# A change to a kernel

A Trainium2 kernel in raw Bass. Each change is traced through the code before it is run; then its result is given, and at the end why.

## The inputs

From the reference program:

~~~python
D_MODEL = 1024
BATCH = 1
SEQ = 256
DEPTH = 2
N_MEM = 256
HEAD_DIM = 64
MIX_WIDTH = D_MODEL
MEM_HEADS = 4
MEM_WIDTH = MEM_HEADS * HEAD_DIM
MAIN_WIDTH = MIX_WIDTH - MEM_WIDTH
SB_HEADS = MAIN_WIDTH // HEAD_DIM
CONV_WIDTH = 3
D_FF = -(-8 * D_MODEL // (3 * 256)) * 256
N_A_LAYERS = DEPTH // 2
N_B_LAYERS = DEPTH - N_A_LAYERS
BLOCK_Q = 128
EPS = 1e-6
DEPTH_2 = 1
GRID_W = 64
CTX_LEN = 256
N_MOD = 6
SGU_WIDTH = 1024
SGU_CHUNK = 128
SGU_GROUPS = 8
SGU_GROUP_DIM = SGU_WIDTH // SGU_GROUPS
GLA_HEADS = 4
GLA_KEY_DIM = D_MODEL // 2
GLA_VAL_DIM = D_MODEL
GLA_HEAD_K = GLA_KEY_DIM // GLA_HEADS
GLA_HEAD_V = GLA_VAL_DIM // GLA_HEADS
GLA_RANK = 16
GLA_GATE_NORMALIZER = 16.0
GLA_CHUNK = 64
D_FF_2 = 2816
CONV_K = 3
IN_SPLITS = (SGU_WIDTH, SGU_WIDTH, GLA_KEY_DIM, GLA_VAL_DIM, D_MODEL, D_MODEL, GLA_KEY_DIM, GLA_VAL_DIM, 2 * GLA_RANK)
D_IN = sum(IN_SPLITS)
OFF_KVG = sum(IN_SPLITS[:6])
_drawn_inputs = setup_inputs
def setup_inputs(seed=0):
    out = dict(first_inputs(seed))
    for name, value in second_inputs(seed + 1).items():
        if name != "x":
            out[name + "_2"] = value
    return out
def setup_inputs(seed=0):
    import zlib
    import numpy as np
    out = dict(_drawn_inputs(seed))
    spreads = {}
    factors = {'kv_norm': 17.176,
     'ffn_norm': 3.302,
     'mem_norm': 8.0,
     'final_norm': 2.761,
     'ctx_2': 3.027,
     'c_ctx_2': 4.365,
     'b_ada_2': 5.273,
     'sgu_ln_g_2': 26.73,
     'sgu_ln_b_2': 200.0,
     'sgu_b_2': 13.506,
     'gla_w2_2': 3.039,
     'gla_b2_2': 8.0,
     'gla_norm_g_2': 15.176,
     'ffn_conv_b_2': 64.0,
     'norm2_g_2': 5.302}
    for name, (base, spread) in spreads.items():
        noise = np.random.default_rng([zlib.crc32(name.encode()), seed]).standard_normal(out[name].shape)
        drawn = base * np.exp(spread * noise) if base else spread * noise
        out[name] = __import__('jax').numpy.asarray(drawn.astype(out[name].dtype))
    for name, factor in factors.items():
        out[name] = (out[name] * factor).astype(out[name].dtype)
    return out
~~~

## The kernel

This version passes the check below. Parts that the changes do not touch are left out, as marked.

~~~python
from contextlib import ExitStack
from itertools import chain
import numpy as np
import concourse.bass as bass
from concourse import mybir
P = 128
D = 1024
KC = D // P
T = 256
TT = T // P
FF = 2816
FC = FF // P
# ... lines 13 to 17 left out
NMOD = 48
# ... lines 19 to 21 left out
ROWS, COLS = 4, 64
# ... lines 23 to 31 left out
AX = mybir.AxisListType.X
FFN_SLOTS = 3 * FC
STAGES = [("mem_k0", 2), ("mem_v0", 2), ("a_q", 2), ("a_c", MC), ("a_u", MC), ("a_b", MC), ("w_o0", KC),
# ... lines 35 to 38 left out
          ("r", KC), ("ga", KC), ("gb", KC), ("br_a", KC), ("br_b", KC), ("w_o2", KC), ("ffn2", FFN_SLOTS)]
# ... lines 40 to 54 left out
for _n in range(N_SLOTS):
    LOADS.append(("slot", _n))
    LOADS += [("mod", _a) for _a in MODS_AFTER.get(_n, ())]
# ... lines 58 to 66 left out
def gate_slot(l, j):
    return AT[f"ffn{l}"] + (2 * j if j < 2 else 4 + 3 * (j - 2))
def up_slot(l, j):
    return gate_slot(l, j) + 1
def down_slot(l, j):
    return gate_slot(l, j + 2) + 2 if j + 2 < FC else AT[f"ffn{l}"] + FFN_SLOTS - (FC - j)
VEC_PARTS = [("mem_norm", 8), ("mix0", 8), ("mix1", 8), ("kv", 8), ("ffn0", 8), ("ffn1", 8), ("final", 8),
             ("norm1", 8), ("norm2", 8), ("final2", 8), ("conv", 3 * MC), ("b_ada", NMOD),
             ("gla_b2", 2 * GH), ("gla_g", 8), ("sgu_g", 8), ("sgu_b", 8), ("fconv", 9 * FC), ("fconv_b", FC), ("halves", 2)]
VEC_AT, VEC_N = {}, 0
for _name, _n in VEC_PARTS:
    VEC_AT[_name] = VEC_N
    VEC_N += _n
CHAINS = {
    "inverse_rms": ("quartered", "rs_ln", "rs_square", "rs"),
# ... lines 82 to 87 stand in the diff
    "decay_dve": ("decay_min", "decay", "scan", "decay_left", "kd"),
    "scores_dve": ("sc", "sc_sum"),
    "vs_dve": ("vs_stats", "vs_var", "vs_unit"),
    "x_added": ("x_add_even", "x_add"),
    "conv_dve": ("conv1", "conv2"),
    "zeroed": ("init", "cu_zero", "img_zero"),
    "modulation": ("mod_dot", "mod"),
    "spatial_dve": ("sg_bias", "sg_scaled", "sg_gated", "sg_lo"),
}
SEMAPHORE = {name: chain for chain, names in CHAINS.items() for name in names}
class Signals:
# ... lines 99 to 106 left out
    def mark(self, name, *index, by=1):
        sem = SEMAPHORE.get(name, name)
        self.count[sem] = self.count.get(sem, 0) + by
        assert (name, *index) not in self.value, (name, index)
        self.value[(name, *index)] = self.count[sem]
        return self.sem(name), by
    def past(self, name, *index):
        return self.sem(name), self.table[(name, *index)] if self.table else 1
class Pace:
    def __init__(self):
        self.at = 1
    def to(self, step):
        while self.at < step:
            self.at += 1
# ... lines 121 to 141 left out
def norm_low(tag, k):
    return ("norm_lo_dve", tag, k)
# ... lines 144 to 146 left out
def build(nc, table, stream, vec, xT, memT, ctxT, c_rows, sq_consts, masks, scan_mask, sgu_bc, sgu_wT, gla_w2, out):
    pe, act, dve, pool, sp = nc.tensor, nc.scalar, nc.vector, nc.gpsimd, nc.sync
    with ExitStack() as ctx:
        def sb(name, shape, dt=F32):
            return ctx.enter_context(nc.sbuf_tensor(name, shape, dt))
        signals = Signals(nc, ctx, table)
        mark, past = signals.mark, signals.past
        raw = [sb(f"raw{r}", [P, D]) for r in range(RAW)]
        w_hi = [sb(f"w_hi{r}", [P, D], F32R) for r in range(RING)]
        w_lo = [sb(f"w_lo{r}", [P, D], F32R) for r in range(RING)]
        X = sb("X", [P, KC, T])
        H = (sb("H_hi", [P, KC, T], F32R), sb("H_lo", [P, KC, T], F32R))
        Y = (sb("Y_hi", [P, KC, T], F32R), sb("Y_lo", [P, KC, T], F32R))
        SQ = sb("SQ", [P, KC, T])
        RS = sb("RS", [P, 2, T])
        G = [(sb(f"G_hi{i}", [P, T], F32R), sb(f"G_lo{i}", [P, T], F32R)) for i in range(2)]
        GF = sb("GF", [P, T])
        consts = sb("consts", [P, 3 * P])
        mask_sb = sb("mask_sb", [P, 3, P], U32)
        scan_m = sb("scan_m", [P, T])
        V = sb("V", [P, VEC_N])
        MOD = sb("MOD", [P, NMOD, 2])
        GS = sb("GS", [P, 3, KC])
        CROW = sb("CROW", [P, D])
        EPS_COL = sb("EPS_COL", [P, 1])[:]
        small = sb("small", [P, 64])
        W2 = sb("W2", [P, 512])
        LR = sb("LR", [P, 2, T])
        with ExitStack() as shared:
            ARENA = shared.enter_context(nc.sbuf_tensor("ARENA", [P, 24832], F32))
# ... lines 177 to 183 stand in the diff
            v = ARENA[:, at:at + n]
            if len(shape) == 1:
                return v
            names = "abc"[:len(shape)]
            return v.rearrange(f"p ({' '.join(names)}) -> p {' '.join(names)}",
                               **{names[i]: shape[i] for i in range(1, len(shape))})
        PS = ctx.enter_context(nc.psum_tensor("PS", [P, 8, 512], F32))
        IDENT, ONES, TRI = (consts[:, k * P:(k + 1) * P] for k in range(3))
        causal = mask_sb[:, 0]
        MEM = area(0, KC, T)
# ... lines 194 to 217 left out
        CKI, CKD = KI, KD
        ST = [area(at, 2 * GH, 256) for at in (16384, 18432, 12288)]
        ST_LAST = [CROW[:, k * 256:(k + 1) * 256] for k in range(GH)] + [two[:, k] for two in (LR, RS) for k in range(2)]
        SC = KD
        SCF = SC.rearrange("p d h (t c) -> p d (h t) c", t=TT)
        LA = SQ[:].rearrange("p (d h) t -> p d h t", d=2)
        KDT = SQ[:].rearrange("p c (a t) -> p (c a) t", a=2)
        RS4 = QD[:, 0]
        DEC = small[:, 32:64].rearrange("p (d h n) -> p d h n", d=2, h=GH)
        IMGS = area(0, 2, ROWS + 2, COLS + 2)
# ... lines 228 to 233 stand in the diff
            return V[:, at:at + 1]
        SH1, SC1, G1, SH2, SC2, G2 = (lambda c, b=0, k=k: MOD[:, 8 * k + c, b:b + 1] for k in range(6))
        def state(m, i):
            return ST[m][:, i] if m < GN - 1 else ST_LAST[i]
        def conv_sum(j):
            return PS[:, 2 * (j % 2), T:2 * T].rearrange("p (r c) -> p r c", r=ROWS)
        def up_product(j):
            return PS[:, 2 * (j % 2) + 1, T:2 * T]
        def in_flight(g):
            g = g % IN_FLIGHT
# ... lines 244 to 254 left out
        def sync_program():
# ... lines 256 to 258 left out
            for i, (kind, n) in enumerate(LOADS):
# ... lines 260 to 264 left out
                if (kind, n) == ("slot", 1):
                    sp.dma_start(X[:], xT).then_inc(*mark("x_in", by=16))
# ... lines 267 to 279 left out
        def pe_program():
# ... lines 281 to 295 left out
            def tall(o, h, ready=None, within=None, order=range(KC)):
                nonlocal n
                r = slot()
                for k in order:
                    if ready:
                        pe.wait_ge(*past(*ready[k]))
                    if within and k == KC - 2:
                        within()
                    w = slice(k * P, (k + 1) * P)
                    last = mm3(o, w_hi[r][:, w], w_lo[r][:, w], h[0][:, k], h[1][:, k], k == order[0], k == order[-1])
                last.then_inc(*mark("used", n))
                n += 1
            def wide(outs, h, width, part):
# ... lines 309 to 319 left out
                last.then_inc(*mark("used", n))
                n += 1
            def project(stage, count, h, release, side=None, ready=None, steps=1, order=range(KC)):
                assert n == AT[stage], (stage, n)
                for i in range(count):
                    b = bank_of(n)
                    claim(b)
                    tall(PS[:, b, 0:T], h, ready if i == 0 else None, order=order)
                    emptied[b] = [release(i)]
                    if side:
                        side.step(steps)
# ... lines 331 to 357 left out
            def residual_sum(l):
                claim(4)
                pe.wait_ge(*past("sq_sum", l, KC - 1))
                mm(PS[:, 4, 0:T], ONES, SQ[:, 0]).then_inc(*mark("sum", f"res{l}"))
                emptied[4] = [("rs", f"res{l}")]
# ... lines 363 to 412 left out
            def down(l, j):
# ... lines 414 to 423 left out
                last.then_inc(*mark("used", n))
# ... lines 425 to 629 left out
            def launch_norms():
# ... lines 631 to 637 left out
                pe.wait_ge(*past("rs", "mem0"))
# ... lines 639 to 664 left out
            project("mem_k1", 2, Y, lambda i: ("km", 1, i), side, [norm_low("mem1", k) for k in range(KC)])
            project_tokens("mem_v1", 256, Y, (0, 1), ("vm", 1), side)
            project("b_qm", 2, H, lambda i: ("qm", 1, i), None, [norm_low("mix1", k) for k in range(KC)])
# ... lines 668 to 670 left out
            kv_ready = [norm_low("kv", k) for k in range(KC)]
            for i in range(MC):
                b = bank_of(n)
                claim(b)
                tall(PS[:, b, 0:T], Y, kv_ready if i == 0 else None)
# ... lines 676 to 680 left out
            project("ctx_lr", 1, CX, lambda i: ("lr", 0), side, [norm_low("ctx", k) for k in range(KC)])
# ... lines 682 to 692 left out
            project("lr", 1, H2, lambda i: ("lr", 1), side, [norm_low("norm1", k) for k in range(KC)])
            project("k", GH, H2, lambda i: ("kb", 1, i), side)
            project("q", GH, H2, lambda i: ("qb", i), side)
            project_tokens("v0", 512, H2, (0, 1), ("vb", 1, 0), side)
            project_tokens("v1", 512, H2, (2, 3), ("vb", 1, 1), side)
            side.finish()
            side = Side(linear_attention())
            project("u", KC, H2, lambda i: ("u", i), side)
            project_tokens("vs0", 512, H2, (0, 1), ("vsb", 0), side)
            project_tokens("vs1", 512, H2, (2, 3), ("vsb", 1), side)
            project("r", KC, H2, lambda i: ("r", i), side)
            project("ga", KC, H2, lambda i: ("ga", i), side)
            project("gb", KC, H2, lambda i: ("gb", i), side)
            project("br_a", KC, Y2, lambda i: ("br_a", i), side, [("sg_lo", c // 2) for c in range(KC)])
# ... lines 707 to 723 stand in the diff
                down(2, j - 2)
            down(2, FC - 2)
            down(2, FC - 1)
            assert n == N_SLOTS
            sum_squares("out")
        def act_program():
            n = 0
            def exp_set():
                act.preload_act_table_set("natural_log_exp_and_others")
            def fill():
# ... lines 734 to 736 left out
                at = raw_of("slot", n)
                act.wait_ge(*past(f"loaded{at}", "slot", n))
                if n >= RING:
                    act.wait_ge(*past("used", n - RING))
                act.activation(w_hi[n % RING][:], raw[at][:], ACT.Copy).then_inc(*mark("hi", n))
                n += 1
            def squares(tag, src, ready, at=SQ):
                for c in range(0, KC, 2):
                    if ready:
                        act.wait_ge(*past(*ready[c // 2]))
                    act.activation(at[:, c:c + 2], src[:, c:c + 2], ACT.Square).then_inc(*mark("sq", tag, c // 2))
            def power(tag, dst, src, scale, ready):
                act.wait_ge(*past(*ready))
                act.activation(dst, src, ACT.Ln, bias=EPS_COL, scale=scale).then_inc(*mark("rs_ln", tag))
                act.wait_ge(*past("rs_ln", tag))
                act.activation(dst, dst, ACT.Exp, scale=-0.5).then_inc(*mark("rs", tag))
            def copy_quarters(tag, b=4):
                act.wait_ge(*past("quarters", tag))
                act.activation(RS_OF[tag], PS[:, b, 0:T], ACT.Copy).then_inc(*mark("quartered", tag))
            def inverse_rms(tag, b=4):
                if tag in RS_OF:
                    power(tag, RS_OF[tag], PS[:, b, 0:T], 1.0 / (32 * D), ("sum", tag))
                else:
                    power(tag, RS[:, 0], PS[:, b, 0:T], 1.0 / D, ("sum", tag))
            def norm_his(tag, dst, shift=None, via=SQ):
                for c in range(KC + 1):
                    if c:
                        k = c - 1
                        act.wait_ge(*past("norm", tag, k))
                        if shift is None:
                            act.activation(dst[0][:, k], via[:, k], ACT.Copy).then_inc(*mark("norm_hi", tag, k))
                        else:
                            act.activation(dst[0][:, k], via[:, k], ACT.Identity,
                                           bias=shift(k)).then_inc(*mark("norm_hi", tag, k))
                    yield
            def whole(task, fills=0):
                left = KC + 1 - fills
                while True:
                    left -= 1
                    if fills and -fills <= left < 0:
                        fill()
                    if next(task, "end") == "end":
                        return
# ... lines 780 to 782 left out
            def project(stage, count, evac, side=None, steps=1, then=None):
                for i in range(count):
                    evac(i, AT[stage] + i)
                    if then and i == count - 1:
                        then(i)
                    fill()
                    if then and i != count - 1:
                        then(i)
                    if side:
                        side.step(steps)
            def copied(dst, name, *index):
                def evac(i, s):
                    act.wait_ge(*past("used", s))
                    act.activation(dst[:, i], PS[:, bank_of(s), 0:T], ACT.Copy).then_inc(*mark(name, *index, i))
                return evac
            def keep_lr(s):
                def evac(i, at):
                    act.wait_ge(*past("used", at))
                    act.activation(LR[:, s], PS[:, bank_of(at), 0:T], ACT.Copy).then_inc(*mark("lr", s))
                return evac
            def left(i, s):
                pass
            def project_tokens(stage, width, dst, banks, name, index, side, steps=1):
                parts = KC * width // D
                for part in range(parts):
                    if part == parts - 1:
                        act.wait_ge(*past("used", AT[stage] + part))
                        act.activation(dst, PS[:, banks[0]:banks[1] + 1, 0:width],
                                       ACT.Copy).then_inc(*mark(name, *index))
                    fill()
                    side.step(steps)
            def memory_attention(l):
# ... lines 815 to 826 left out
                for h in range(MEMH):
# ... lines 828 to 830 left out
                    act.activation(PT[:, h], PS[:, bs[h]], ACT.Copy).then_inc(*mark("ma_pt", l, h))
                for c in range(2):
                    yield from pace.to(10 + l + c)
                    act.wait_ge(*past("ma_out", l, c))
                    act.activation(Y_MEM[l][0][:, MC + c], PS[:, 4 + c, 0:T],
                                   ACT.Copy).then_inc(*mark("ma_hi", l, c))
                yield from pace.to(12 + l)
            def residual_square(l, into=None, g=None):
                def then(i):
                    act.wait_ge(*past("added", l, i))
                    act.activation(SQ[:, i], X[:, i], ACT.Square).then_inc(*mark("res_sq", l, i))
                    if into is not None:
                        act.activation(into[0][:, i], X[:, i], ACT.Copy, scale=g(i)).then_inc(*mark("h_hi", l, i))
                return then
            def hidden(l, j):
                act.wait_ge(*past("hidden", l, j))
                if j > 1:
                    act.wait_ge(*past("used", down_slot(l, j - 2)))
                act.activation(G[j % 2][0][:], up_product(j), ACT.Copy).then_inc(*mark("g_hi", l, j))
# ... lines 850 to 853 left out
            def ffn(l, tail=None):
                for j in range(FC):
                    beside = tail if j >= FC - 6 else None
                    act.wait_ge(*past("gate", l, j))
                    act.activation(GF[:], GF[:], ACT.Silu).then_inc(*mark("silu", l, j))
# ... lines 859 to 876 left out
            def stick_group(g):
# ... lines 878 to 886 left out
                act.activation(LN[:, hs], LN[:, hs], ACT.Ln, bias=1.0).then_inc(*mark("softplus", g))
# ... lines 888 to 891 left out
            def stick_outputs():
                pace = Pace()
                for c in range(1, MC, 2):
                    yield from pace.to(14 + c)
                    act.wait_ge(*past("so", c))
                    act.activation(H[0][:, c - 1:c + 1], PS[:, 2 + c // 2].rearrange("p (c t) -> p c t", c=2),
                                   ACT.Copy).then_inc(*mark("so_hi", c // 2))
# ... lines 899 to 907 left out
            def block1_end():
# ... lines 909 to 912 left out
                act.activation(RS[:, 0], PS[:, 4, 0:T], ACT.Copy).then_inc(*mark("quartered", "final"))
# ... lines 914 to 918 left out
                act.activation(RS[:, 1], LR[:, 1], ACT.Exp, scale=-1.0).then_inc(*mark("rs_square", "final"))
                act.activation(RS[:, 0], LR[:, 1], ACT.Exp, scale=-0.5).then_inc(*mark("rs", "final"))
# ... lines 921 to 924 left out
                act.activation(RS[:, 1], RS[:, 1], ACT.Exp, scale=-0.5).then_inc(*mark("rs", "norm1"))
                yield from pace.to(8)
                yield from norm_his("norm1", H2, lambda c: SH1(c))
            def log_decays(s, tmp, pace):
                for d in range(2):
                    yield from pace.to(2 + d)
                    act.wait_ge(*past("decay_z", s, d))
                    for hh in range(GH):
                        act.activation(tmp[:, d, hh], PS[:, 4 + 2 * d + hh // 2, (hh % 2) * T:(hh % 2 + 1) * T],
                                       ACT.Abs, bias=gain("gla_b2", d * GH + hh)).then_inc(*mark("decay_abs", s, d, hh))
# ... lines 935 to 937 left out
                    act.activation(tmp[:, d], tmp[:, d], ACT.Ln, bias=1.0).then_inc(*mark("decay_ln", s, d))
# ... lines 939 to 941 left out
            def transposed_kd(s, pace, steps):
                for d in range(2):
                    yield from pace.to(steps[d])
                    act.wait_ge(*past("kd_turned", s, d))
                    act.activation(KDT[:, 8 * d:8 * d + 8],
                                   PS[:, 4 + 2 * d:6 + 2 * d].rearrange("p b (i t) -> p (b i) t", i=4),
                                   ACT.Copy).then_inc(*mark("kdt", s, d))
            def context_states():
# ... lines 950 to 955 left out
                for i in range(2):
                    yield from pace.to(16 + i)
                    act.wait_ge(*past("ctx_state", i))
                    act.activation(ST[0][:, 4 * i:4 * i + 4],
                                   PS[:, 4 + 2 * i:6 + 2 * i].rearrange("p b (i v) -> p (b i) v", i=2),
                                   ACT.Copy).then_inc(*mark("st0", i))
# ... lines 962 to 973 left out
            def spatial_high(c):
                act.wait_ge(*past("sg_gated", c // 2))
                act.activation(Y2[0][:, c - 1:c + 1], UB[:, c - 1:c + 1], ACT.Copy).then_inc(*mark("sg_hi", c // 2))
# ... lines 977 to 1021 left out
            def ob_split(hh):
                act.wait_ge(*past("ob", hh))
                act.activation(H2[0][:, 2 * hh:2 * hh + 2], SQ[:, 2 * hh:2 * hh + 2],
                               ACT.Copy).then_inc(*mark("ob_hi", hh))
            exp_set()
            act.wait_ge(*past("vec_in"))
            for half in range(2):
                act.wait_ge(*past(f"mem_half{half}"))
                for k in range(4 * half, 4 * half + 4):
                    act.activation(Y[0][:, k], MEM[:, k], ACT.Copy,
                                   scale=gain("mem_norm", k)).then_inc(*mark("norm_hi", "mem0", k))
# ... lines 1033 to 1048 left out
            act.wait_ge(*past("used", AT["mem_v0"] + 1))
# ... lines 1050 to 1054 left out
            def conv_first(i):
                act.wait_ge(*past("cu", i))
                act.activation(CV[:, i], CU[:, i, 0:T], ACT.Copy,
                               scale=gain("conv", i)).then_inc(*mark("conv0", i))
            def gated_hi(i):
                act.wait_ge(*past("gated", i))
                act.activation(Y[0][:, i], CV[:, i], ACT.Copy).then_inc(*mark("gated_hi", i))
# ... lines 1062 to 1073 left out
            def mix1_norm():
# ... lines 1075 to 1078 left out
                yield from norm_his("mix1", H)
# ... lines 1080 to 1082 left out
            side = Side(norm_his("kv", Y))
# ... lines 1084 to 1102 left out
            project("w_o1", KC, left, then=residual_square(1, H2, lambda c: gain("ffn1", c)))
# ... lines 1104 to 1118 left out
            side.finish()
            side = Side(linear_attention())
            project("u", KC, copied(UB, "u"), side)
            project_tokens("vs0", 512, VSB[:, :, 0:512], (0, 1), "vsb", (0,), side)
            project_tokens("vs1", 512, VSB[:, :, 512:1024], (2, 3), "vsb", (1,), side)
            project("r", KC, copied(RB, "r"), side)
            project("ga", KC, copied(GA, "ga"), side)
            project("gb", KC, copied(GB, "gb"), side)
            project("br_a", KC, left, side)
            side.finish()
            def merged_hi(i):
# ... lines 1130 to 1146 stand in the diff
                if j:
                    act.wait_ge(*past("hidden", 2, j - 1))
                act.activation(GF[:], PS[:, 2 * (j % 2), T:2 * T], ACT.Gelu).then_inc(*mark("gelu", j))
            for j in range(FC):
                conv_gate(j)
                if j:
                    conv_value(j - 1)
                fill()
                fill()
                if j:
                    hidden(2, j - 1)
                if j > 1:
                    fill()
            conv_value(FC - 1)
            fill()
            hidden(2, FC - 1)
            fill()
            exp_set()
            squares("out", X, [("x_add", 2, c) for c in range(KC // 2)])
            copy_quarters("out")
            inverse_rms("out")
        def dve_program():
            n = 0
            def fill():
                nonlocal n
                if n < N_SLOTS and lo_by(n) == "lo_dve":
                    dve.wait_ge(*past("hi", n))
                    dve.tensor_tensor(w_lo[n % RING][:], raw[raw_of("slot", n)][:], w_hi[n % RING][:],
                                      ALU.subtract).then_inc(*mark("lo_dve", n))
# ... lines 1176 to 1178 left out
            def modulation(a):
                at = raw_of("mod", a)
                dve.wait_ge(*past(f"loaded{at}", "mod", a))
# ... lines 1182 to 1184 left out
                if a < CTX_MODS:
                    if a:
                        dve.wait_ge(*past("mod_dot", a - 1, 1))
                    dve.scalar_tensor_tensor(SQ[:, 0:4].rearrange("p c t -> p (c t)"), raw[at][:], 1.0, CTX_ROW,
                                             ALU.mult, ALU.mult,
                                             accum_out=MOD[:, a, 1:2]).then_inc(*mark("mod_dot", a, 1))
                    dve.wait_ge(*past("mod_dot", a, 1))
                dve.scalar_tensor_tensor(raw[at][:], raw[at][:], 1.0, CROW[:], ALU.mult, ALU.mult,
                                         accum_out=MOD[:, a, 0:1]).then_inc(*mark("mod_dot", a, 0))
                if a % KC == KC - 1:
                    k, both = a // KC, 2 if a < CTX_MODS else 1
                    group, at = slice(KC * k, KC * k + KC), VEC_AT["b_ada"] + KC * k
                    dve.wait_ge(*past("mod_dot", a, 0))
                    dve.tensor_tensor(MOD[:, group, 0:both], MOD[:, group, 0:both],
                                      V[:, at:at + KC].unsqueeze(2).to_broadcast([P, KC, both]),
                                      ALU.add).then_inc(*mark("mod", k))
            def norms(tag, src, g, rs, dst, shift=None, via=SQ):
                dve.wait_ge(*past("rs", rs[0]))
                for c in range(KC + 1):
                    if c < KC:
                        dve.scalar_tensor_tensor(via[:, c], src[:, c], g(c), rs[1], ALU.mult,
                                                 ALU.mult).then_inc(*mark("norm", tag, c))
                    if c:
                        k = c - 1
                        if shift is not None:
                            dve.wait_ge(*past("norm_hi", tag, k))
                            dve.scalar_tensor_tensor(dst[1][:, k], via[:, k], shift(k), dst[0][:, k], ALU.add,
                                                     ALU.subtract).then_inc(*mark("norm_lo_dve", tag, k))
                        else:
                            dve.wait_ge(*past("norm_hi", tag, k))
                            dve.tensor_tensor(dst[1][:, k], via[:, k], dst[0][:, k],
                                              ALU.subtract).then_inc(*mark("norm_lo_dve", tag, k))
                    yield
            def whole(task, fills=0):
                left = KC + 1 - fills
                while True:
                    left -= 1
                    if fills and -fills <= left < 0:
                        fill()
                    if next(task, "end") == "end":
                        return
# ... lines 1226 to 1237 left out
            def project(stage, count, evac, side=None, then=None):
                for i in range(count):
                    evac(i, AT[stage] + i)
                    if then and i == count - 1:
                        then(i)
                    fill()
                    if then and i != count - 1:
                        then(i)
                    if side:
                        side.step()
            def memory_attention(l):
# ... lines 1249 to 1269 left out
                for c in range(2):
                    yield from pace.to(10 + l + c)
                    dve.wait_ge(*past("ma_hi", l, c))
                    dve.tensor_tensor(Y_MEM[l][1][:, MC + c], PS[:, 4 + c, 0:T], Y_MEM[l][0][:, MC + c],
                                      ALU.subtract).then_inc(*mark("ma_lo", l, c))
                yield from pace.to(12 + l)
            def residual(l, scale=None):
                def evac(i, s):
                    dve.wait_ge(*past("used", s))
                    if scale is None:
                        dve.tensor_tensor(X[:, i], PS[:, bank_of(s), 0:T], X[:, i],
                                          ALU.add).then_inc(*mark("added", l, i))
                    else:
                        dve.scalar_tensor_tensor(X[:, i], PS[:, bank_of(s), 0:T], scale(i), X[:, i], ALU.mult,
                                                 ALU.add).then_inc(*mark("added", l, i))
                return evac
            def residual_low(l, into, g):
                def then(i):
                    dve.wait_ge(*past("h_hi", l, i))
                    dve.scalar_tensor_tensor(into[1][:, i], X[:, i], g(i), into[0][:, i], ALU.mult,
                                             ALU.subtract).then_inc(*mark("h_lo", l, i))
                return then
            def hidden_low(l, j):
                dve.wait_ge(*past("g_hi", l, j))
                dve.tensor_tensor(G[j % 2][1][:], up_product(j), G[j % 2][0][:],
                                  ALU.subtract).then_inc(*mark("g_lo", l, j))
            def ffn(l, tail=None):
                dve.wait_ge(*past("rs", f"res{l}"))
                for j in range(FC):
                    side = tail if j >= FC - 6 else None
                    p = j % 2
                    dve.wait_ge(*past("used", gate_slot(l, j)))
                    if j:
                        dve.wait_ge(*past("hidden", l, j - 1))
                    dve.tensor_tensor(GF[:], PS[:, 2 * p, 0:T], RS[:, 0], ALU.mult).then_inc(*mark("gate", l, j))
# ... lines 1305 to 1308 left out
                    dve.wait_ge(*past("used", up_slot(l, j)))
                    dve.wait_ge(*past("silu_rs", l, j))
                    dve.tensor_tensor(up_product(j), PS[:, 2 * p + 1, 0:T], GF[:],
                                      ALU.mult).then_inc(*mark("hidden", l, j))
# ... lines 1313 to 1326 left out
            def add_down(l, scale=None):
                dve.wait_ge(*past("used", down_slot(l, FC - 1)))
                for b in range(KC // 2):
                    two = slice(2 * b, 2 * b + 2)
                    if scale is None:
                        dve.tensor_tensor(X[:, two], PS[:, 4 + b].rearrange("p (a t) -> p a t", a=2), X[:, two],
                                          ALU.add).then_inc(*mark("x_add", l, b))
                    else:
                        dve.scalar_tensor_tensor(X[:, 2 * b], PS[:, 4 + b, 0:T], scale(2 * b), X[:, 2 * b], ALU.mult,
                                                 ALU.add).then_inc(*mark("x_add_even", l, b))
                        dve.scalar_tensor_tensor(X[:, 2 * b + 1], PS[:, 4 + b, T:2 * T], scale(2 * b + 1),
                                                 X[:, 2 * b + 1], ALU.mult,
                                                 ALU.add).then_inc(*mark("x_add", l, b))
            def stick_group(g):
# ... lines 1341 to 1350 left out
                dve.scalar_tensor_tensor(LN[:, hs], ZS[:, hs], 0.0, LN[:, hs], ALU.max,
                                         ALU.add).then_inc(*mark("minus_log_not", g))
# ... lines 1353 to 1360 left out
                dve.scalar_tensor_tensor(ZS[:, hs], PS[:, 6:8, 0:NB], -1.0, ZS[:, hs], ALU.mult,
                                         ALU.add).then_inc(*mark("log_a", g))
# ... lines 1363 to 1369 left out
            def stick_outputs():
                pace = Pace()
                for c in range(1, MC, 2):
                    yield from pace.to(14 + c)
                    dve.wait_ge(*past("so_hi", c // 2))
                    dve.tensor_tensor(H[1][:, c - 1:c + 1], PS[:, 2 + c // 2].rearrange("p (c t) -> p c t", c=2),
                                      H[0][:, c - 1:c + 1], ALU.subtract).then_inc(*mark("so_lo", c // 2))
            def scaled_gain(i, k, b, name):
                at = VEC_AT[name]
                dve.scalar_tensor_tensor(GS[:, i], MOD[:, 8 * k:8 * k + 8, b], 1.0, V[:, at:at + 8], ALU.add,
                                         ALU.mult).then_inc(*mark("gs", i))
# ... lines 1381 to 1388 left out
            def context_norm():
                dve.wait_ge(*past("mod", 1))
                scaled_gain(0, 1, 1, "norm1")
                scaled_gain(1, 1, 0, "norm1")
                dve.wait_ge(*past("gs", 1))
                f = VEC_AT["final"]
                dve.tensor_tensor(GS[:, 1], GS[:, 1], V[:, f:f + KC], ALU.mult).then_inc(*mark("gs_final"))
# ... lines 1396 to 1405 left out
            def block1_end():
# ... lines 1407 to 1411 left out
                dve.tensor_tensor(RS[:, 1], PS[:, 5, 0:T], RS[:, 1], ALU.mult).then_inc(*mark("norm_square"))
                dve.wait_ge(*past("rs", "norm1"))
                dve.tensor_tensor(RS[:, 1], RS[:, 0], RS[:, 1], ALU.mult).then_inc(*mark("rs_both"))
# ... lines 1415 to 1426 left out
            def log_decays(s, tmp, pace, steps):
# ... lines 1428 to 1435 left out
                for d in range(2):
# ... lines 1437 to 1442 left out
                    for hh in range(GH):
# ... lines 1444 to 1447 left out
                        dve.tensor_tensor_scan(dst, first, src, 0.0, ALU.mult,
                                               ALU.add).then_inc(*mark("scan", s, d, hh))
# ... lines 1450 to 1456 left out
            def context_states():
# ... lines 1458 to 1463 left out
                for c in range(KC):
                    dve.scalar_tensor_tensor(SB[:, c], PS[:, 4 + c // 4, (c % 4) * P:(c % 4 + 1) * P], gain("sgu_b", c),
                                             SB[:, c], ALU.mult, ALU.add).then_inc(*mark("sg_bias", c))
                for d in range(2):
# ... lines 1468 to 1470 left out
                    dve.tensor_tensor(CKD[:, d], LA[:, d, :, e:e + 1].to_broadcast([P, GH, T]), LA[:, d],
                                      ALU.subtract).then_inc(*mark("decay_left", 0, d))
# ... lines 1473 to 1485 left out
            def vs_units():
                mv = small[:, 24:28].rearrange("p (t a) -> p t a", t=2)
                dve.wait_ge(*past("rs", "sgu"))
# ... lines 1489 to 1491 left out
            def spatial_gated(c):
                two = slice(c - 1, c + 1)
                dve.wait_ge(*past("sg", c // 2))
                for k in range(2):
                    v = PS[:, 3, k * T:(k + 1) * T].rearrange("p (t q) -> p t q", t=TT)
                    dve.scalar_tensor_tensor(v, v, gain("sgu_g", c - 1 + k),
                                             SB[:, c - 1 + k].unsqueeze(1).to_broadcast([P, TT, P]), ALU.mult,
                                             ALU.add).then_inc(*mark("sg_scaled", c // 2, k))
# ... lines 1500 to 1503 left out
            def spatial_low(c):
                two = slice(c - 1, c + 1)
                dve.wait_ge(*past("sg_hi", c // 2))
                dve.tensor_tensor(Y2[1][:, two], UB[:, two], Y2[0][:, two],
                                  ALU.subtract).then_inc(*mark("sg_lo", c // 2))
            def states(step, half):
                for i in (2 * half, 2 * half + 1, GH + 2 * half, GH + 2 * half + 1):
# ... lines 1511 to 1516 left out
                    dve.scalar_tensor_tensor(state(step + 1, i), ST[step][:, i], DEC[:, d, hh, cn:cn + 1],
                                             PS[:, 4 + i // 2, (i % 2) * 256:(i % 2 + 1) * 256], ALU.mult,
                                             ALU.add).then_inc(*mark("st", step, i))
            def kept_decay(d):
# ... lines 1521 to 1524 left out
                dve.tensor_tensor(k4, b4[:, :, e:e + 1].to_broadcast([P, GH * GN, GCH]), b4,
                                  ALU.subtract).then_inc(*mark("decay_left", 1, d))
# ... lines 1527 to 1544 left out
            def linear_attention():
# ... lines 1546 to 1577 left out
                dve.tensor_tensor(SC[:, 0], SC[:, 0], SC[:, 1], ALU.add).then_inc(*mark("sc_sum"))
# ... lines 1579 to 1602 left out
            def ob_low(hh):
                two = slice(2 * hh, 2 * hh + 2)
                dve.wait_ge(*past("ob_hi", hh))
                dve.tensor_tensor(H2[1][:, two], SQ[:, two], H2[0][:, two],
                                  ALU.subtract).then_inc(*mark("ob_lo", hh))
            dve.memset(EPS_COL, EPS).then_inc(*mark("init", 0))
            dve.wait_ge(*past("vec_in"))
            for half in range(2):
                dve.wait_ge(*past(f"mem_half{half}"))
                for k in range(4 * half, 4 * half + 4):
                    dve.wait_ge(*past("norm_hi", "mem0", k))
                    dve.scalar_tensor_tensor(Y[1][:, k], MEM[:, k], gain("mem_norm", k), Y[0][:, k], ALU.mult,
                                             ALU.subtract).then_inc(*mark("norm_lo_dve", "mem0", k))
# ... lines 1616 to 1627 left out
            dve.wait_ge(*past("rs", "mem0"))
            for i in range(2):
                dve.wait_ge(*past("used", AT["mem_k0"] + i))
# ... lines 1631 to 1636 left out
            def conv_input(i, s):
                dve.wait_ge(*past("used", s))
# ... lines 1639 to 1641 left out
            def conv_rest(i):
                dve.wait_ge(*past("conv0", i))
                dve.scalar_tensor_tensor(CV[:, i], CU[:, i, 1:T + 1], gain("conv", MC + i), CV[:, i], ALU.mult,
                                         ALU.add).then_inc(*mark("conv1", i))
                dve.wait_ge(*past("conv1", i))
                dve.scalar_tensor_tensor(CV[:, i], CU[:, i, 2:T + 2], gain("conv", 2 * MC + i), CV[:, i], ALU.mult,
                                         ALU.add).then_inc(*mark("conv2", i))
            def gate_b(i, s):
                dve.wait_ge(*past("used", s))
                dve.wait_ge(*past("conv2", i))
                dve.tensor_tensor(CV[:, i], PS[:, bank_of(s), 0:T], CV[:, i], ALU.mult).then_inc(*mark("gated", i))
            def gated_low(i):
                dve.wait_ge(*past("gated_hi", i))
                dve.tensor_tensor(Y[1][:, i], CV[:, i], Y[0][:, i], ALU.subtract).then_inc(*mark("gated_lo", i))
# ... lines 1656 to 1659 left out
            project("a_u", MC, conv_input, side, then=conv_rest)
            project("a_b", MC, gate_b, side, then=gated_low)
            side.finish()
            project("w_o0", KC, residual(0), then=residual_low(0, H, lambda c: gain("ffn0", c)))
            ffn(0, Side(memory_norm(), context_norm()))
            add_down(0)
            side = Side(nothing(2), norms("mix1", X, lambda c: gain("mix1", c), ("mix1", RS[:, 0]), H))
# ... lines 1667 to 1681 left out
            project("w_o1", KC, residual(1), then=residual_low(1, H2, lambda c: gain("ffn1", c)))
# ... lines 1683 to 1692 left out
            def branch_a(i, s):
                dve.wait_ge(*past("used", s))
# ... lines 1695 to 1697 left out
            side.finish()
            dve.wait_ge(*past("mod", 4))
            scaled_gain(2, 4, 0, "norm2")
            def branch_b(i, s):
                dve.wait_ge(*past("used", s))
                dve.wait_ge(*past("sig_b"))
                dve.tensor_tensor(GB[:, i], PS[:, bank_of(s), 0:T], GB[:, i], ALU.mult).then_inc(*mark("br_b", i))
                dve.wait_ge(*past("br_b", i))
                dve.tensor_tensor(GB[:, i], GA[:, i], GB[:, i], ALU.add).then_inc(*mark("merged", i))
            def merged_low(i):
# ... lines 1708 to 1717 stand in the diff
                    r0, c0 = t // 3, t % 3
                    if m:
                        dve.wait_ge(*past("taps", j, m - 1))
                    dve.scalar_tensor_tensor(conv_sum(j), IMGS[:, j % 2, r0:r0 + ROWS, c0:c0 + COLS],
                                             gain("fconv", j + t * FC), conv_sum(j), ALU.mult,
# ... lines 1723 to 1736 stand in the diff
                if j > 1:
                    fill()
            conv_value(FC - 1)
            fill()
            hidden_low(2, FC - 1)
            fill()
            dve.wait_ge(*past("mod", 5))
            add_down(2, lambda c: G2(c))
            dve.wait_ge(*past("rs", "out"))
            for c in range(KC):
                dve.scalar_tensor_tensor(OUT[:, c], X[:, c], gain("final2", c), RS[:, 0], ALU.mult,
                                         ALU.mult).then_inc(*mark("final", c))
        def pool_program():
            n = 0
            def fill():
                nonlocal n
                if n < N_SLOTS and lo_by(n) == "lo_pool":
                    pool.wait_ge(*past("hi", n))
                    pool.tensor_tensor(w_lo[n % RING][:], raw[raw_of("slot", n)][:], w_hi[n % RING][:],
                                       ALU.subtract).then_inc(*mark("lo_pool", n))
# ... lines 1757 to 1765 left out
            def square_sum(l, i):
# ... lines 1767 to 1769 left out
                if i:
                    pool.tensor_tensor(SQ[:, 0], SQ[:, 0], SQ[:, i], ALU.add).then_inc(*mark("sq_sum", l, i))
# ... lines 1772 to 1780 left out
            def ffn(l):
                for j in range(FC):
                    pool.wait_ge(*past("silu", l, j))
                    pool.tensor_tensor(GF[:], GF[:], RS[:, 0], ALU.mult).then_inc(*mark("silu_rs", l, j))
# ... lines 1785 to 1804 left out
            def linear_attention():
# ... lines 1806 to 1809 left out
                for half in range(2):
                    yield from pace.to(36 + 2 * half)
                    pool.wait_ge(*past("rs", f"head{half}"))
# ... lines 1813 to 1852 left out
def layout(i):
# ... lines 1854 to 1856 left out
    at = np.cumsum([0, 8, 8, 4, 8, 8, 8, 4, 8])
# ... lines 1858 to 1918 left out
~~~

## The check

Each version is built for the chip and then run in the instruction-level simulator with its race detector on. The run must end, and the outputs must be finite and agree with the reference within bounds. A version can fail by a data race, a semaphore race, a deadlock, NaN or inf, wrong values, a read of memory that it has not written, or a refusal by the build. The simulator fills memory that was never written with NaN and refuses most reads of bytes that still belong to an earlier tile.

## Change 1, to the kernel above

~~~diff
--- before.py
+++ after.py
@@ -82,6 +82,7 @@
     "stick_act": ("z_abs", "z_exp", "softplus", "a"),
     "decay_act": ("decay_abs", "decay_exp", "decay_ln", "kd_exp", "q_exp", "k_exp", "dec"),
     "conv_act": ("img", "conv_mid"),
+    "shift_dve": ("shift_lo", "scaled", "bias"),
     "gates_act": ("vs_gelu", "u_gelu", "sig_r", "sig_a", "sig_b"),
     "memory_dve": ("ma_max0", "ma_max", "ma_rc", "ma_prob", "ma_lo"),
     "stick_dve": ("z_kept", "minus_log_not", "log_not_first", "log_not", "log_a", "am_part", "am"),
@@ -177,7 +178,8 @@
         sb("below", [P, 15488])
         CX_lo, CX_hi = sb("CX_lo", [P, KC, T], F32R), sb("CX_hi", [P, KC, T], F32R)
         CX = (CX_hi, CX_lo)
-        sb("above", [P, 24832 - 19584])
+        U_lo, U_hi = sb("U_lo", [P, KC, T + 2], F32R), sb("U_hi", [P, KC, T + 2], F32R)
+        sb("above", [P, 24832 - 19584 - 2 * KC * (T + 2)])
         def area(at, *shape):
             n = int(np.prod(shape))
             assert at + n <= 24832
@@ -228,6 +230,9 @@
         OUT = area(0, KC, T)
         H2, Y2 = Y, H
         RS_COLS = small[:, 32:34]
+        SHIFTED = small[:, 0:4]
+        SH2_COLS = MOD[:, 24:32, 0:1].to_broadcast([P, KC, 2])
+        U_TOKENS = (U_hi[:, :, 0:T], U_lo[:, :, 0:T])
         RS_OF = {"mem0": RS[:, 1], "mix0": RS[:, 0], "mix1": RS[:, 0], "ctx": LR[:, 1], "out": RS[:, 0]}
         def gain(name, c):
             at = VEC_AT[name] + c
@@ -707,17 +712,17 @@
             side.finish()
             project("br_b", KC, H2, lambda i: ("br_b", i), None, [("ob_lo", c // 2) for c in range(KC)])
             project("w_o2", KC, Y2, lambda i: ("added", 2, i), None, [("merged_lo", i) for i in range(KC)])
-            residual_sum(2)
-            def conv_gate_up(j, ready=None):
+            def conv_gate_up(j, ready=None, within=None):
                 p = j % 2
                 claim(2 * p)
                 assert n == gate_slot(2, j)
-                tall(PS[:, 2 * p, 0:T], H2, ready)
+                tall(PS[:, 2 * p, 0:T + 2], (U_hi, U_lo), ready, within)
                 emptied[2 * p] = [("gelu", j)]
                 claim(2 * p + 1)
-                tall(PS[:, 2 * p + 1, 0:T], H2)
+                tall(PS[:, 2 * p + 1, 0:T + 2], (U_hi, U_lo))
                 emptied[2 * p + 1] = [("g_lo", 2, j)]
-            conv_gate_up(0, [norm_low("norm2", k) for k in range(KC)])
+            pe.wait_ge(*past("shift_lo"))
+            conv_gate_up(0, [("h_lo", 2, k) for k in range(KC)], lambda: residual_sum(2))
             conv_gate_up(1)
             for j in range(2, FC):
                 conv_gate_up(j)
@@ -1130,17 +1135,24 @@
                 act.wait_ge(*past("merged", i))
                 act.activation(Y2[0][:, i], GB[:, i], ACT.Copy).then_inc(*mark("merged_hi", i))
             project("br_b", KC, left, then=merged_hi)
-            project("w_o2", KC, left, then=residual_square(2))
+            act.wait_ge(*past("gs", 2))
+            act.wait_ge(*past("mod", 3))
+            act.activation(U_hi[:, :, T:T + 2], SH2_COLS, ACT.Copy).then_inc(*mark("shift_hi"))
+            project("w_o2", KC, left, then=residual_square(2, U_TOKENS, lambda c: GS[:, 2, c:c + 1]))
             inverse_rms("res2")
-            whole(norm_his("norm2", H2, lambda c: SH2(c)))
             act.preload_act_table(ACT.Gelu)
             def conv_gate(j):
                 b = 2 * (j % 2)
                 img = PS[:, b, 0:T].rearrange("p (r c) -> p r c", r=ROWS)
+                inner = IMGS[:, j % 2, 1:ROWS + 1, 1:COLS + 1]
+                bias = SHIFTED[:, j % 2:j % 2 + 1]
                 act.wait_ge(*past("used", gate_slot(2, j)))
+                act.wait_ge(*past("scaled", j, 0))
+                act.wait_ge(*past("bias", j, 0))
                 act.wait_ge(*past("taps", j - 2, 7) if j > 1 else past("img_zero"))
-                act.activation(IMGS[:, j % 2, 1:ROWS + 1, 1:COLS + 1], img, ACT.Copy).then_inc(*mark("img", j))
-                act.activation(conv_sum(j), img, ACT.Identity, bias=gain("fconv_b", j),
+                act.activation(inner, img, ACT.Identity, bias=bias).then_inc(*mark("img", j))
+                act.wait_ge(*past("img", j))
+                act.activation(conv_sum(j), inner, ACT.Identity, bias=gain("fconv_b", j),
                                scale=gain("fconv", j + 4 * FC)).then_inc(*mark("conv_mid", j))
             def conv_value(j):
                 act.wait_ge(*past("taps", j, 7))
@@ -1708,10 +1720,20 @@
                 dve.wait_ge(*past("merged_hi", i))
                 dve.tensor_tensor(Y2[1][:, i], GB[:, i], Y2[0][:, i], ALU.subtract).then_inc(*mark("merged_lo", i))
             project("br_b", KC, branch_b, then=merged_low)
-            project("w_o2", KC, residual(2, lambda c: G1(c)))
+            dve.memset(IMGS, 0.0).then_inc(*mark("img_zero"))
             dve.wait_ge(*past("gs", 2))
-            whole(norms("norm2", X, lambda c: GS[:, 2, c:c + 1], ("res2", RS[:, 0]), H2, lambda c: SH2(c)))
-            dve.memset(IMGS, 0.0).then_inc(*mark("img_zero"))
+            dve.wait_ge(*past("mod", 3))
+            dve.wait_ge(*past("shift_hi"))
+            dve.tensor_tensor(U_lo[:, :, T:T + 2], SH2_COLS, U_hi[:, :, T:T + 2],
+                              ALU.subtract).then_inc(*mark("shift_lo"))
+            project("w_o2", KC, residual(2, lambda c: G1(c)),
+                    then=residual_low(2, U_TOKENS, lambda c: GS[:, 2, c:c + 1]))
+            def scaled(j, i):
+                half = PS[:, 2 * (j % 2) + i, 0:T]
+                dve.wait_ge(*past("used", gate_slot(2, j) + i))
+                dve.tensor_tensor(half, half, RS[:, 0], ALU.mult).then_inc(*mark("scaled", j, i))
+                at = 2 * i + j % 2
+                dve.tensor_copy(SHIFTED[:, at:at + 1], PS[:, 2 * (j % 2) + i, T:T + 1]).then_inc(*mark("bias", j, i))
             def conv_taps(j):
                 dve.wait_ge(*past("conv_mid", j))
                 for m, t in enumerate((0, 1, 2, 3, 5, 6, 7, 8)):
@@ -1723,14 +1745,19 @@
                                              ALU.add).then_inc(*mark("taps", j, m))
             def conv_value(j):
                 dve.wait_ge(*past("gelu", j))
-                dve.wait_ge(*past("used", up_slot(2, j)))
-                dve.tensor_tensor(up_product(j), PS[:, 2 * (j % 2) + 1, 0:T], GF[:],
-                                  ALU.mult).then_inc(*mark("hidden", 2, j))
+                dve.wait_ge(*past("bias", j, 1))
+                dve.wait_ge(*past("scaled", j, 1))
+                dve.scalar_tensor_tensor(up_product(j), PS[:, 2 * (j % 2) + 1, 0:T],
+                                         SHIFTED[:, 2 + j % 2:3 + j % 2], GF[:], ALU.add,
+                                         ALU.mult).then_inc(*mark("hidden", 2, j))
+            dve.wait_ge(*past("rs", "res2"))
             for j in range(FC):
+                scaled(j, 0)
                 if j:
                     conv_value(j - 1)
                 fill()
                 conv_taps(j)
+                scaled(j, 1)
                 fill()
                 if j:
                     hidden_low(2, j - 1)
~~~

### Trace

1. Hunks in order.
- CHAINS gains `shift_dve`, one semaphore for `shift_lo`, `scaled` and `bias`.
- The arena's `above` filler is split into `U_lo`, `U_hi` ([P, 8, 258], F32R) and a smaller filler.
- New views: `SHIFTED` = small[:, 0:4], `SH2_COLS` = MOD[:, 24:32] repeated twice, and `U_TOKENS`.
- PE: `residual_sum(2)` moves inside gate 0, outputs widen to T+2, the operand becomes U, and a `shift_lo` wait is added.
- ACT: `shift_hi` is added, w_o2 also writes U_hi, norm2 is gone, and `conv_gate` adds a bias and reads `inner` for the middle tap.
- DVE: `memset(IMGS)` moves ahead of w_o2, `shift_lo` and `residual_low(2, ...)` are added, norm2 is gone, and `scaled(j, i)` is added.
- DVE `conv_value` becomes a three-operand op and waits for `rs res2`.

2. Arena addresses. below ends at 15488, CX_lo at 17536 and CX_hi at 19584. Each U is 8·258 = 2064 words, so U_lo is 19584..21648 and U_hi is 21648..23712. The filler is 24832−19584−4128 = 1120, and the sum is 24832 exactly. The allocation does not grow past ARENA.

3. Algebra. The old operand was X·gs·rs + shift. rs depends on the token, the PSUM column, so W·(X·gs)·rs + W·shift is the same. Columns 256 and 257 carry shift, and column 256 of the product is W·shift. `scaled` multiplies only 0:T, so the bias stays unscaled, as required. The gate writes product + bias only into the inner image, so the padding stays zero. The middle tap reads `inner`, with the bias inside it. The up path computes (up + bias)·GF. G1, and G2 in `add_down`, are untouched. The values agree.

4. Can the extra columns be overwritten before they are read? Gate j writes bank 2p, columns 0:258, and `conv_sum(j)` is 256:512 of that bank. ACT's `conv_mid` writes there only after `past("bias", j, 0)`. In the up bank, `hidden` overwrites 256:512 after the `bias` (j,1) wait. Both are closed. 258 fp32 values take 1032 bytes of a 2 KiB bank.

5. Bank reuse by PE. Gate 2 returns to bank 0 after `gelu` 0, which follows all eight taps of j=0, themselves after `scaled` (0,0). Up 2 takes bank 1 after `g_lo` (2,0), after hidden and `scaled` (0,1). The first matmul's bit clearing over the bank meets no live group. `within` puts the sum into bank 4 between k=5 and k=6 of gate 0. The Trainium skill's PSUM page makes the cleared region one bank, so bank 0's partial sums survive.

6. Do ACT and DVE meet in a bank? At j=1, DVE scales bank 2, and ACT enters that bank only after `scaled` and `bias`. DVE taps wait for `conv_mid`. While DVE runs taps or scales bank 3, ACT may run `gelu` 0 in bank 0 and `hidden(2, 0)` in bank 1. DVE enters bank 1 again through `hidden_low`, behind `g_hi`, and through `scaled(2,1)`, which needs PE's up 2, itself behind `g_lo` 0. At j=21 the parity is the same. No meeting.

7. Semaphores. All `shift_dve` increments come from DVE in program order: shift_lo 1; j=0 gives 2, 3 and 4, 5; j=1 gives 6 to 9; j=21 ends at 89. Each wait names a unique cumulative value from one queue. `shift_hi` has one increment. `h_hi` and `h_lo` gain l=2 after l=1 on the same engines.

8. Could the earlier DVE waits deadlock? In w_o2, evac then fill keeps ACT's fills RING slots ahead. For DVE, with k slots ready at j=0: `scaled(0,0)` needs k≥1. `scaled(0,1)` comes after one fill and needs k+1≥2. At j=1, gate offset 2 has k+2 fills and up offset 3 has k+3. At j=2, offset 4 has k+4 and offset 5 has k+5. At j=3, offset 7 has k+7. k≥1 is enough throughout. `scaled(j,0)` before `conv_value(j-1)` adds nothing, since gelu j−1 already follows ACT's `conv_gate(j)`, which waits for that gate slot.

9. The move of the sum: ACT's `inverse_rms("res2")` waits for PE's k=6. PE waits there for `h_lo` up to k=5 and for Pool's `sq_sum`, and neither needs rs. ACT has emitted every h_hi by then. DVE waits for rs only after all of w_o2. No cycle. ACT's waits on `gs` 2 and `mod` 3 are met because DVE emits gs 2 before br_b, after mod 4.

10. First reads. PE waits for `shift_lo`, which follows `shift_hi`, so columns 256:258 of both halves are written. Tokens: `h_lo` (2,k) covers U_hi and U_lo for chunk k. `SHIFTED` is written at 2i + j%2, and ACT reads j%2 while DVE reads 2 + j%2. Its rewrite at j+2 follows DVE's wait for `conv_mid` j, and ACT's bias read came before that. Borders of IMGS: memset, ACT's `img_zero` wait, then conv_mid, then taps.

11. Operand rules. `scaled` and `hidden` take one PSUM tensor each, with RS and GF from SBUF. PSUM writes are fp32. `SH2_COLS` is a zero-step source, with one partition dimension. ACT takes a [P,1] bias and scale. All legal. The moving width of 258 is below 512 and even.

12. GF: `gelu` j still waits `hidden` j−1. RS[:, 0] is read until `scaled(21,1)`, and its next writer follows x_add through squares and quarters. The table order, Ln/Exp and then Gelu, is as it was.

13. What else lives in the U and IMGS words? The bases of GA and GB are left out. IMGS is zeroed by DVE after its wait for `merged_hi` 7, which followed `merged` 7, so the readers of GA are done, and those of GB through `merged_lo` 6. The U tokens are written after `added` (2,i), again behind them. `shift_hi` is looser: ACT has waited for `merged` 7, its own fill, `gs` 2 and `mod` 3, while `merged_lo` 7 on DVE may still read GB[:, 7]. If GB[:, 7] covered one of the column pairs such as 21904..21906, that would race. The ST views ending at 20480 are dead. The printed lines place no live buffer there, so this remains open, not found.

14. Weighing: no printed line shows a fault. The riskiest access is ACT's early write of U_hi[:, :, T:T+2]. Its reader is closed by `pe.wait_ge(*past("shift_lo"))`, and only the unseen place of GB could spoil it, as a data race. The forecast is a pass.

Verdict before the run: it passes the check (chance of passing: 77 in 100).

### Result

The version passed the check. It also gave the right result on a Trainium2 chip.

## Why change 1 passed

A near version failed with a data race:

~~~text
PsumBankConflict: PSUM bank conflict (core 0): DVE READ(PS) and the earlier Activation READ(PS) both use PSUM bank 0, partitions 0-31, and nothing orders them: the earlier instruction is Activation instruction #751 and engine DVE is only synchronized with Activation instructions through #750.
Prior Instruction I-12326 : ACT Activation wait:S[used]>=291 out=[dt.float32@small_set:[[64, 128], [1, 1]]] in=[dt.float32@PS_set+256:[[4096, 128], [1, 1]], 0, 1, 0] func=ActivationFunctionType.Copy  update:S[shift_act]++1
[cut]
~~~

From that version to this one:

~~~diff
--- before.py
+++ after.py
@@ -83,6 +83,5 @@
     "decay_act": ("decay_abs", "decay_exp", "decay_ln", "kd_exp", "q_exp", "k_exp", "dec"),
     "conv_act": ("img", "conv_mid"),
-    "shift_act": ("shift_hi", "bias"),
-    "shift_dve": ("shift_lo", "scaled"),
+    "shift_dve": ("shift_lo", "scaled", "bias"),
     "gates_act": ("vs_gelu", "u_gelu", "sig_r", "sig_a", "sig_b"),
     "memory_dve": ("ma_max0", "ma_max", "ma_rc", "ma_prob", "ma_lo"),
@@ -1149,7 +1148,6 @@
                 bias = SHIFTED[:, j % 2:j % 2 + 1]
                 act.wait_ge(*past("used", gate_slot(2, j)))
-                act.activation(bias, PS[:, b, T:T + 1], ACT.Copy).then_inc(*mark("bias", j, 0))
+                act.wait_ge(*past("scaled", j, 0))
                 act.wait_ge(*past("bias", j, 0))
-                act.wait_ge(*past("scaled", j, 0))
                 act.wait_ge(*past("taps", j - 2, 7) if j > 1 else past("img_zero"))
                 act.activation(inner, img, ACT.Identity, bias=bias).then_inc(*mark("img", j))
@@ -1158,9 +1156,4 @@
                                scale=gain("fconv", j + 4 * FC)).then_inc(*mark("conv_mid", j))
             def conv_value(j):
-                act.wait_ge(*past("used", up_slot(2, j)))
-                if j > 1:
-                    act.wait_ge(*past("hidden", 2, j - 2))
-                act.activation(SHIFTED[:, 2 + j % 2:3 + j % 2], PS[:, 2 * (j % 2) + 1, T:T + 1],
-                               ACT.Copy).then_inc(*mark("bias", j, 1))
                 act.wait_ge(*past("taps", j, 7))
                 if j:
@@ -1740,4 +1733,6 @@
                 dve.wait_ge(*past("used", gate_slot(2, j) + i))
                 dve.tensor_tensor(half, half, RS[:, 0], ALU.mult).then_inc(*mark("scaled", j, i))
+                at = 2 * i + j % 2
+                dve.tensor_copy(SHIFTED[:, at:at + 1], PS[:, 2 * (j % 2) + i, T:T + 1]).then_inc(*mark("bias", j, i))
             def conv_taps(j):
                 dve.wait_ge(*past("conv_mid", j))
@@ -1758,7 +1753,7 @@
             dve.wait_ge(*past("rs", "res2"))
             for j in range(FC):
+                scaled(j, 0)
                 if j:
                     conv_value(j - 1)
-                scaled(j, 0)
                 fill()
                 conv_taps(j)
~~~

The weak place is the gate bank, which DVE scales and ACT then reads. In `scaled(j, i)` one queue now does both jobs: the `tensor_tensor` on columns 0:T, then the `tensor_copy` of column T. ACT's first access follows `act.wait_ge(*past("scaled", j, 0))` and `act.wait_ge(*past("bias", j, 0))`. In the near version ACT made the copy itself, behind only the `used` wait for that slot, while DVE's scaling also waited only for `used`. The message fits: a Copy from `PS_set+256` into `small_set`, updating `shift_act`, against a DVE read of bank 0. Bank 0 means an even j. The message does not name the DVE side or j. In the near version's loop `scaled(0, 0)` is the only DVE read of a gate bank that does not wait behind ACT's copy, since the taps wait for `conv_mid` and from j=1 on `scaled(j, 0)` stands behind `conv_value(j - 1)`, which waits for `gelu` j−1. Disjoint columns do not help: the message applies the rule per bank, and the Trainium skill's PSUM page says two engines' reads on one bank and quadrant collide, ScalarE with VectorE included.

ACT's wait for `scaled`, which in the near version stood after the copy, also makes order matter. DVE's `conv_value(j - 1)` waits for `gelu` j−1, which ACT issues after `conv_gate(j)`, which waits for `scaled` (j,0). The call `scaled(j, 0)` stands first in the loop, so no cycle closes. The near version had the reverse order, which closes the cycle from j=1 on; its run reported the race instead.

The trace in hindsight. The forecast was right. Step 6, with step 4's `bias` wait, decided it.

Step 6 is false at "While DVE runs taps or scales bank 3, ACT may run `gelu` 0": `gelu` 0 follows `scaled` (1,0), and DVE's `conv_value(0)` waits for it before taps 1 and `scaled(1,1)`. Only ACT's `hidden(2, 0)` can overlap them.

Step 1 is false where it has `conv_value` wait for `rs res2`: that wait stands once before the loop, ahead of `scaled(0, 0)`, and `conv_value` itself waits for `gelu` j, `bias` (j,1) and `scaled` (j,1).

Step 9 is false at "PE waits there for `h_lo` up to k=5": `tall` waits for `ready[k]` before `within()`, so up to k=6. No cycle follows.

Step 13 left GB's place open, as its line is left out; the run reported no race there. Step 8's lead of ACT's and DVE's fills was assumed from left-out lines. Who used `small[:, 0:4]` earlier was not traced; the run reported nothing.

To carry over. When a change makes ScalarE and VectorE both read a fresh matmul result, check that a wait orders them per PSUM bank and quadrant, even for reads of disjoint columns. Then check that the added wait is signalled before the signalling engine blocks on work that the waiting one issues behind that wait.
